# A change to a kernel

A Trainium2 kernel in Tile for eight cores. Each change is traced through the code before it is run; then its result is given, and at the end why.

## The reference

~~~python
import math
import jax, jax.numpy as jnp
from jax import lax
import numpy as np
D_MODEL = 1024
BATCH = 1
SEQ = 512
DEPTH = 2
HEAD_DIM = 64
N_HEADS_DSWA = 8
DSWA_GROUPS = ((128, 1), (512, 4), (2048, 16))
N_HEADS_DIFF = 4
DIFF_VDIM = 2 * HEAD_DIM
WIDTH_DSWA = N_HEADS_DSWA * HEAD_DIM
WIDTH_DIFF = N_HEADS_DIFF * DIFF_VDIM
MIX_WIDTH = WIDTH_DSWA + WIDTH_DIFF
IN_SPLITS = (WIDTH_DSWA,) * 4 + (WIDTH_DIFF,) * 4
IN_COLS = sum(IN_SPLITS)
ROPE_THETA = 500000.0
ROPE_DIM = HEAD_DIM // 4
PLE_DIM = 256
Q_BLOCK = 128
RMS_EPS = 1e-6
SUBLN_EPS = 1e-5
kernel_name = "hymba_dswa_diffattn_ple"
def rmsnorm(x, g, eps=RMS_EPS):
    xf = x.astype(jnp.float32)
    y = xf * lax.rsqrt(jnp.mean(xf * xf, axis=-1, keepdims=True) + eps)
    return (y * g.astype(jnp.float32)).astype(x.dtype)
def rope_partial(x, pos):
    half = ROPE_DIM // 2
    inv = jnp.power(ROPE_THETA, -jnp.arange(half, dtype=jnp.float32) * (2.0 / ROPE_DIM))
    ang = pos.astype(jnp.float32)[:, None] * inv[None, :]
    cos, sin = jnp.cos(ang), jnp.sin(ang)
    xr = x[..., :ROPE_DIM].astype(jnp.float32)
    x1, x2 = xr[..., :half], xr[..., half:]
    rot = jnp.concatenate([x1 * cos - x2 * sin, x2 * cos + x1 * sin], axis=-1).astype(x.dtype)
    return jnp.concatenate([rot, x[..., ROPE_DIM:]], axis=-1)
def dilated_window_group(q, k, v, window, dilation):
    b, h, s, dh = q.shape
    w = window // dilation
    unit = w * dilation
    sp = -(-s // unit) * unit
    L = sp // dilation
    nb = L // w
    def to_blocks(t):
        t = jnp.pad(t, ((0, 0), (0, 0), (0, sp - s), (0, 0)))
        t = t.reshape(b, h, L, dilation, dh).swapaxes(2, 3)
        return t.reshape(b, h, dilation, nb, w, dh)
    def with_prev(t):
        prev = jnp.pad(t[:, :, :, :-1], ((0, 0), (0, 0), (0, 0), (1, 0), (0, 0), (0, 0)))
        return jnp.concatenate([prev, t], axis=4)
    qb = to_blocks(q)
    kc = with_prev(to_blocks(k))
    vc = with_prev(to_blocks(v))
    sc = jnp.einsum('bhrnqd,bhrnkd->bhrnqk', qb, kc).astype(jnp.float32) * (dh ** -0.5)
    i = jnp.arange(w)[:, None]
    j = jnp.arange(2 * w)[None, :]
    dist = w + i - j
    band = (dist >= 0) & (dist <= w)
    mask = band[None] & ((jnp.arange(nb)[:, None, None] > 0) | (j >= w)[None])
    sc = jnp.where(mask, sc, -jnp.inf)
    m = jnp.max(sc, axis=-1, keepdims=True)
    e = jnp.exp(sc - m)
    den = jnp.sum(e, axis=-1)
    o = jnp.einsum('bhrnqk,bhrnkd->bhrnqd', e, vc.astype(jnp.float32)) / den[..., None]
    lse = m[..., 0] + jnp.log(den)
    def from_blocks(t):
        rest = t.shape[5:]
        t = t.reshape((b, h, dilation, L) + rest).swapaxes(2, 3)
        return t.reshape((b, h, sp) + rest)[:, :, :s]
    return from_blocks(o), from_blocks(lse)
def dilated_attention(q, k, v):
    outs, lses = [], []
    for window, dilation in DSWA_GROUPS:
        o, lse = dilated_window_group(q, k, v, window, dilation)
        outs.append(o)
        lses.append(lse)
    wts = jax.nn.softmax(jnp.stack(lses, axis=0), axis=0)
    return jnp.sum(wts[..., None] * jnp.stack(outs, axis=0), axis=0).astype(q.dtype)
def diff_attention(q, k, v, lam, lambda_init, subln_gain):
    b, h, _, s, dh = q.shape
    nq = s // Q_BLOCK
    qb = q.reshape(b, h, 2, nq, Q_BLOCK, dh).transpose(3, 0, 1, 2, 4, 5)
    kpos = jnp.arange(s)
    def block(args):
        qblk, idx = args
        qpos = idx * Q_BLOCK + jnp.arange(Q_BLOCK)
        sc = jnp.einsum('bhcqd,bhckd->bhcqk', qblk, k).astype(jnp.float32) * (dh ** -0.5)
        causal = kpos[None, :] <= qpos[:, None]
        pr = jax.nn.softmax(jnp.where(causal, sc, -jnp.inf), axis=-1)
        a = pr[:, :, 0] - lam * pr[:, :, 1]
        return jnp.einsum('bhqk,bhkd->bhqd', a.astype(v.dtype), v)
    o = lax.map(block, (qb, jnp.arange(nq)))
    o = o.transpose(1, 2, 0, 3, 4).reshape(b, h, s, DIFF_VDIM)
    return rmsnorm(o, subln_gain, SUBLN_EPS) * (1.0 - lambda_init)
def hybrid_layer(h, p_i, layer_idx, norm_gain, w_in, w_out, lq1, lk1, lq2, lk2,
                 subln_gain, ple_norm_gain, w_ple_gate, w_ple):
    b, s, _ = h.shape
    pos = jnp.arange(s)
    u = rmsnorm(h, norm_gain) @ w_in
    qa, ka, va, ga, qd, kd, vd, gd = jnp.split(u, list(np.cumsum(IN_SPLITS)[:-1]), axis=-1)
    def heads_a(t):
        return t.reshape(b, s, N_HEADS_DSWA, HEAD_DIM).transpose(0, 2, 1, 3)
    qa_h = rope_partial(heads_a(qa), pos)
    ka_h = rope_partial(heads_a(ka), pos)
    oa = dilated_attention(qa_h, ka_h, heads_a(va))
    oa = oa.transpose(0, 2, 1, 3).reshape(b, s, WIDTH_DSWA)
    def heads_b(t):
        return t.reshape(b, s, N_HEADS_DIFF, 2, HEAD_DIM).transpose(0, 2, 3, 1, 4)
    qd_h = rope_partial(heads_b(qd), pos)
    kd_h = rope_partial(heads_b(kd), pos)
    vd_h = vd.reshape(b, s, N_HEADS_DIFF, DIFF_VDIM).transpose(0, 2, 1, 3)
    lambda_init = 0.8 - 0.6 * math.exp(-0.3 * layer_idx)
    lam = (jnp.exp(jnp.sum(lq1.astype(jnp.float32) * lk1.astype(jnp.float32)))
           - jnp.exp(jnp.sum(lq2.astype(jnp.float32) * lk2.astype(jnp.float32)))
           + lambda_init)
    od = diff_attention(qd_h, kd_h, vd_h, lam, lambda_init, subln_gain)
    od = od.transpose(0, 2, 1, 3).reshape(b, s, WIDTH_DIFF)
    y = jnp.concatenate([oa * jax.nn.silu(ga), od * jax.nn.silu(gd)], axis=-1) @ w_out
    h = h + y
    gate = jax.nn.sigmoid(rmsnorm(h, ple_norm_gain) @ w_ple_gate)
    return h + (p_i @ w_ple) * gate
def setup_float32(seed: int = 0) -> dict:
    key = jax.random.key(0)
    ks = jax.random.split(key, 16)
    f32 = jnp.float32
    nrm = lambda k, shape, scale: jax.random.normal(k, shape, f32) * scale
    return {
        "x": nrm(ks[0], (BATCH, SEQ, D_MODEL), 1.0),
        "p": nrm(ks[1], (DEPTH, BATCH, SEQ, PLE_DIM), 1.0),
        "attn_norm_gain": 1.0 + nrm(ks[2], (DEPTH, D_MODEL), 0.02),
        "w_in": nrm(ks[3], (DEPTH, D_MODEL, IN_COLS), D_MODEL ** -0.5),
        "w_out": nrm(ks[4], (DEPTH, MIX_WIDTH, D_MODEL), MIX_WIDTH ** -0.5),
        "lambda_q1": nrm(ks[5], (DEPTH, HEAD_DIM), 0.1),
        "lambda_k1": nrm(ks[6], (DEPTH, HEAD_DIM), 0.1),
        "lambda_q2": nrm(ks[7], (DEPTH, HEAD_DIM), 0.1),
        "lambda_k2": nrm(ks[8], (DEPTH, HEAD_DIM), 0.1),
        "subln_gain": 1.0 + nrm(ks[9], (DEPTH, DIFF_VDIM), 0.02),
        "ple_norm_gain": 1.0 + nrm(ks[10], (DEPTH, D_MODEL), 0.02),
        "w_ple_gate": nrm(ks[11], (DEPTH, D_MODEL, D_MODEL), D_MODEL ** -0.5),
        "w_ple": nrm(ks[12], (DEPTH, PLE_DIM, D_MODEL), 0.5 * PLE_DIM ** -0.5),
        "final_norm_gain": 1.0 + nrm(ks[13], (D_MODEL,), 0.02),
    }
def reference_float32(x, p, attn_norm_gain, w_in, w_out, lambda_q1, lambda_k1, lambda_q2,
              lambda_k2, subln_gain, ple_norm_gain, w_ple_gate, w_ple, final_norm_gain):
    h = x
    for i in range(DEPTH):
        h = hybrid_layer(h, p[i], i, attn_norm_gain[i], w_in[i], w_out[i],
                         lambda_q1[i], lambda_k1[i], lambda_q2[i], lambda_k2[i],
                         subln_gain[i], ple_norm_gain[i], w_ple_gate[i], w_ple[i])
    return rmsnorm(h, final_norm_gain)
_drawn_inputs = setup_float32
def setup_float32(seed=0):
    import zlib
    import numpy as np
    out = dict(_drawn_inputs(seed))
    spreads = {}
    factors = {'attn_norm_gain': 3.275,
     'subln_gain': 6.817,
     'ple_norm_gain': 8.0,
     'final_norm_gain': 2.745}
    for name, (base, spread) in spreads.items():
        noise = np.random.default_rng([zlib.crc32(name.encode()), seed]).standard_normal(out[name].shape)
        drawn = base * np.exp(spread * noise) if base else spread * noise
        out[name] = __import__('jax').numpy.asarray(drawn.astype(out[name].dtype))
    for name, factor in factors.items():
        out[name] = (out[name] * factor).astype(out[name].dtype)
    return out
def setup_inputs():
    return {k: jnp.asarray(v).astype(jnp.bfloat16) for k, v in setup_float32(0).items()}
def reference(**inputs):
    out = reference_float32(**{k: v.astype(jnp.float32) for k, v in inputs.items()})
    return jax.tree.map(lambda v: v.astype(jnp.bfloat16), out)
~~~

## The kernel

This version passes the check below. Lines that stand in the diff are not repeated here, as marked.

~~~python
import math
import ml_dtypes
import numpy as np
import concourse.bass as bass
from concourse import mybir
BF = mybir.dt.bfloat16
HF = mybir.dt.float16
F32 = mybir.dt.float32
ACT = mybir.ActivationFunctionType
OP = mybir.AluOpType
AX = mybir.AxisListType
GROUPS = [list(range(8))]
S, D, L = 512, 1024, 2
NBF = ml_dtypes.bfloat16
def input_shard_spec():
    ax = ("core_a", "core_b", "hbm")
    return {"x": (None, ax, None), "p": (None, None, ax, None)}
def _log_scale():
    best = None
    for m in range(128, 256):
        a = np.float64(m) / 128.0
        b2, b3 = (np.float64(NBF(np.log(c) / a)) for c in (2.0, 3.0))
        err = max(abs(a * b2 - np.log(2.0)), abs(a * b3 - np.log(3.0)))
        if best is None or err < best[0]:
            best = (err, a, b2, b3)
    return best[1:]
def _constants():
    q = np.arange(128)[:, None]
    dist = 384 + q - np.arange(512)[None, :]
    count = (
        ((dist >= 0) & (dist <= 128)).astype(int)
        + ((dist >= 0) & (dist % 4 == 0))
        + ((dist >= 0) & (dist % 16 == 0))
    )
    alpha, b2, b3 = _log_scale()
    mask_a = np.select([count == 1, count == 2, count == 3], [0.0, b2, b3], -1e30)
    tri = np.where(np.arange(128)[None, :] <= q, 0.0, -1e30)
    eye = np.eye(128)
    rot = np.zeros((128, 128))
    inv = 500000.0 ** (-np.arange(8) * (2.0 / 16))
    ang = np.arange(S)[None, :] * inv[:, None]
    cos, sin = np.ones((128, S)), np.zeros((128, S))
    for b in (0, 64):
        for i in range(8):
            rot[b + i + 8, b + i] = -1.0
            rot[b + i, b + i + 8] = 1.0
        for o in (0, 8):
            cos[b + o : b + o + 8] = np.cos(ang)
            sin[b + o : b + o + 8] = np.sin(ang)
    cols = [eye, eye * alpha, rot, tri, mask_a]
    return np.concatenate(cols, axis=1).astype(NBF), np.concatenate([cos, sin], axis=1).astype(np.float16)
def kernel(tc, ins, outs):
    nc = tc.nc
    out = outs[0]
    c_bf, c_hf = _constants()
    const_d = nc.inline_tensor(c_bf, name="consts")
    trig_d = nc.inline_tensor(c_hf, name="trig")
    par = np.zeros((8, 128, 2), np.float32)
    for c in range(8):
        par[c, :, c % 2] = 1.0
    par_d = nc.inline_tensor(par, name="parity")
    with (
# ... lines 63 to 86 stand in the diff
        )
        nc.scalar.dma_start(
            out=gains[16:32, :], in_=ins["ple_norm_gain"].rearrange("l (k p) -> (l k) p", p=128)
        )
        nc.scalar.dma_start(
            out=gains[32:40, :], in_=ins["final_norm_gain"].rearrange("(k p) -> k p", p=128)
# ... lines 93 to 128 stand in the diff
        nc.vector.memset(ones_v[:], 1.0 / 128)
# ... lines 130 to 296 stand in the diff
                nc.scalar.activation(rv[:].rearrange("p h t -> p (h t)"), lnv[:], ACT.Exp, scale=-0.5)
                gg = sb.tile([128, 4, 64], F32, name="gg", tag="gg")
# ... lines 299 to 331 stand in the diff
~~~

## The check

Each version is built for the chip and then run in the instruction-level simulator with its race detector on. The run must end, and the outputs must be finite and agree with the reference within bounds. A version can fail by a data race, a semaphore race, a deadlock, NaN or inf, wrong values, a read of memory that it has not written, or a refusal by the build. The simulator fills memory that was never written with NaN and refuses most reads of bytes that still belong to an earlier tile. Tile gives a tile its slot at its first write; tiles of one tag take their slots in the order in which the code first writes them, while other ready work may be reordered; a deadlock over slots is found when the kernel is built.

## Change 1, to the kernel above

~~~diff
--- before.py
+++ after.py
@@ -63,24 +63,22 @@
         tc.sbuf_pool(name="w", bufs=1) as wp,
         tc.sbuf_pool(name="sb", bufs=1) as sb,
         tc.sbuf_pool(name="sm", bufs=4) as sm,
-        tc.psum_pool(name="acc", bufs=1) as pacc,
-        tc.psum_pool(name="ps", bufs=4) as pps,
+        tc.psum_pool(name="o", bufs=1) as po_,
+        tc.psum_pool(name="s", bufs=3) as ps_,
+        tc.psum_pool(name="t", bufs=3) as pt_,
     ):
         pid = nc.partition_id()
         odd = pid % 2
+        def ps(shape, dt=F32, name="s"):
+            return ps_.tile(shape, dt, name=name, tag="s")
+        def pt(shape, dt=F32, name="t"):
+            return pt_.tile(shape, dt, name=name, tag="t")
         xo = wp.tile([64, D], BF, name="xo")
         nc.sync.dma_start(out=xo[:], in_=ins["x"][0])
         cst = wp.tile([128, 1024], BF, name="cst")
         nc.scalar.dma_start(out=cst[:], in_=const_d[:, :])
-        trig = wp.tile([128, 1024], HF, name="trig")
-        nc.scalar.dma_start(out=trig[:], in_=trig_d[:, :])
         eye, aeye, rot, tri = (cst[:, 128 * i : 128 * i + 128] for i in range(4))
         mask_a = cst[:, 512:1024]
-        cos, sin = trig[:, 0:512], trig[:, 512:1024]
-        parity = wp.tile([128, 2], F32, name="parity")
-        nc.sync.dma_start(
-            out=parity[:], in_=par_d[bass.ds(pid, 1)].rearrange("a p c -> (a p) c")
-        )
         gains = wp.tile([42, 128], BF, name="gains")
         nc.scalar.dma_start(
             out=gains[0:16, :], in_=ins["attn_norm_gain"].rearrange("l (k p) -> (l k) p", p=128)
@@ -93,36 +91,49 @@
         )
         nc.scalar.dma_start(out=gains[40:42, 0:64], in_=ins["subln_gain"][:, 64:128])
         nc.scalar.dma_start(out=gains[40:42, 64:128], in_=ins["subln_gain"][:, 0:64])
-        wq, wv, wg, wo, wpg, wpl = [], [], [], [], [], []
-        for l in range(L):
-            w64 = ins["w_in"][l].rearrange("(k p) (g c) -> p k g c", p=128, c=64)
-            q_ = wp.tile([128, 8, 4, 64], BF, name=f"wq{l}")
+        wq = [wp.tile([128, 8, 4, 64], BF, name=f"wq{l}") for l in range(L)]
+        wv = [wp.tile([128, 8, 192], BF, name=f"wv{l}") for l in range(L)]
+        wg = [wp.tile([128, 8, 128], BF, name=f"wg{l}") for l in range(L)]
+        wo = [wp.tile([128, 8, D], BF, name=f"wo{l}") for l in range(L)]
+        wpg = [wp.tile([128, 8, D], BF, name=f"wpg{l}") for l in range(L)]
+        wpl = [wp.tile([128, 2, D], BF, name=f"wpl{l}") for l in range(L)]
+        w64 = [ins["w_in"][l].rearrange("(k p) (g c) -> p k g c", p=128, c=64) for l in range(L)]
+        def gate(ap):
+            nc.gpsimd.memset(ap, 0.0)
+        def head_cols(l, g):
+            return w64[l][:, :, bass.ds(g, 1), :].rearrange("p k g c -> p k (g c)")
+        def load_q(l):
             for i, seg in enumerate((0, 4, 1, 5)):
-                nc.sync.dma_start(out=q_[:, :, i, :], in_=w64[:, :, bass.ds(8 * seg + pid, 1), :].rearrange("p k g c -> p k (g c)"))
-            v_ = wp.tile([128, 8, 192], BF, name=f"wv{l}")
+                nc.sync.dma_start(out=wq[l][:, :, i, :], in_=head_cols(l, 8 * seg + pid))
+        def load_vg(l):
             for i, g in enumerate((16 + pid, 49 + pid - odd, 48 + pid - odd)):
-                nc.sync.dma_start(out=v_[:, :, 64 * i : 64 * i + 64], in_=w64[:, :, bass.ds(g, 1), :].rearrange("p k g c -> p k (g c)"))
-            g_ = wp.tile([128, 8, 128], BF, name=f"wg{l}")
+                nc.sync.dma_start(out=wv[l][:, :, 64 * i : 64 * i + 64], in_=head_cols(l, g))
             for i, g in enumerate((24 + pid + 32 * odd, 56 + pid - 32 * odd)):
-                nc.sync.dma_start(out=g_[:, :, 64 * i : 64 * i + 64], in_=w64[:, :, bass.ds(g, 1), :].rearrange("p k g c -> p k (g c)"))
-            o_ = wp.tile([128, 8, D], BF, name=f"wo{l}")
+                nc.sync.dma_start(out=wg[l][:, :, 64 * i : 64 * i + 64], in_=head_cols(l, g))
+        def load_out(l):
+            nc.sync.dma_start(out=wpl[l][:], in_=ins["w_ple"][l].rearrange("(k p) c -> p k c", p=128))
             src = ins["w_out"][l].rearrange("(k p) c -> p k c", p=128)
-            nc.sync.dma_start(out=o_[:, 0:4, :], in_=src[:, 0:4, :])
-            nc.sync.dma_start(out=o_[0:64, 4:8, :], in_=src[64:128, 4:8, :])
-            nc.sync.dma_start(out=o_[64:128, 4:8, :], in_=src[0:64, 4:8, :])
-            pg_ = wp.tile([128, 8, D], BF, name=f"wpg{l}")
+            for k in range(4):
+                nc.sync.dma_start(out=wo[l][:, k, :], in_=src[:, k, :])
+            for k in range(4, 8, 2):
+                nc.sync.dma_start(out=wo[l][0:64, k : k + 2, :], in_=src[64:128, k : k + 2, :])
+                nc.sync.dma_start(out=wo[l][64:128, k : k + 2, :], in_=src[0:64, k : k + 2, :])
             src = ins["w_ple_gate"][l].rearrange("(k p) c -> p k c", p=128)
-            nc.sync.dma_start(out=pg_[:, 0:4, :], in_=src[:, 0:4, :])
-            nc.sync.dma_start(out=pg_[:, 4:8, :], in_=src[:, 4:8, :])
-            pl_ = wp.tile([128, 2, D], BF, name=f"wpl{l}")
-            nc.sync.dma_start(out=pl_[:], in_=ins["w_ple"][l].rearrange("(k p) c -> p k c", p=128))
-            for lst, t in zip((wq, wv, wg, wo, wpg, wpl), (q_, v_, g_, o_, pg_, pl_)):
-                lst.append(t)
+            for k in range(8):
+                nc.sync.dma_start(out=wpg[l][:, k, :], in_=src[:, k, :])
+        load_q(0)
+        trig = wp.tile([128, 1024], HF, name="trig")
+        nc.scalar.dma_start(out=trig[:], in_=trig_d[:, :])
+        cos, sin = trig[:, 0:512], trig[:, 512:1024]
+        parity = wp.tile([128, 2], F32, name="parity")
+        nc.sync.dma_start(
+            out=parity[:], in_=par_d[bass.ds(pid, 1)].rearrange("a p c -> (a p) c")
+        )
         po = wp.tile([64, L, 256], BF, name="po")
-        nc.scalar.dma_start(out=po[:], in_=ins["p"].rearrange("l b s d -> s (l b) d"))
+        nc.sync.dma_start(out=po[:], in_=ins["p"].rearrange("l b s d -> s (l b) d"))
         lamv = wp.tile([128, 4, L, 64], BF, name="lamv")
         for i, n in enumerate(("lambda_q1", "lambda_k1", "lambda_q2", "lambda_k2")):
-            nc.scalar.dma_start(out=lamv[:, i], in_=ins[n][:, :].unsqueeze(0).to_broadcast([128, L, 64]))
+            nc.sync.dma_start(out=lamv[:, i], in_=ins[n][:, :].unsqueeze(0).to_broadcast([128, L, 64]))
         ones_d = wp.tile([128, 128], BF, name="ones_d")
         nc.vector.memset(ones_d[:], 1.0 / D)
         ones_v = wp.tile([128, 128], BF, name="ones_v")
@@ -130,167 +141,232 @@
         eps = wp.tile([128, 2], F32, name="eps")
         nc.vector.memset(eps[:, 0:1], 1e-6)
         nc.vector.memset(eps[:, 1:2], 1e-5)
-        gt_ps = pps.tile([128, 42], BF, name="gt_ps", tag="ps")
+        nc.scalar.preload_act_table_set("natural_log_exp_and_others")
+        xt_ps = ps([128, 8, 64], BF)
+        for k in range(8):
+            nc.tensor.transpose(xt_ps[:, k, :], xo[:, 128 * k : 128 * k + 128], eye[0:64, 0:64])
+        h = wp.tile([128, 8, 64], F32, name="h0")
+        nc.vector.tensor_copy(out=h[:], in_=xt_ps[:])
+        gt_ps = pt([128, 42], BF)
         nc.tensor.transpose(gt_ps[:], gains[:], eye[0:42, 0:42])
         gt = wp.tile([128, 42], F32, name="gt")
         nc.vector.tensor_copy(out=gt[:], in_=gt_ps[:])
-        prod = wp.tile([128, 2, L, 64], F32, name="prod")
-        nc.vector.tensor_tensor(out=prod[:], in0=lamv[:, 0::2], in1=lamv[:, 1::2], op=OP.mult)
-        lsum = wp.tile([128, 2, L], F32, name="lsum")
-        nc.vector.tensor_reduce(out=lsum[:], in_=prod[:], axis=AX.X, op=OP.add)
-        lexp = wp.tile([128, 2, L], F32, name="lexp")
-        nc.scalar.activation(lexp[:], lsum[:], ACT.Exp)
-        nlam = wp.tile([128, L], F32, name="nlam")
-        nc.vector.tensor_tensor(out=nlam[:], in0=lexp[:, 1], in1=lexp[:, 0], op=OP.subtract)
-        sgain = wp.tile([128, L], F32, name="sgain")
-        for l in range(L):
-            li = 0.8 - 0.6 * math.exp(-0.3 * l)
-            nc.vector.tensor_scalar_add(nlam[:, l : l + 1], nlam[:, l : l + 1], -li)
-            nc.vector.tensor_scalar_mul(sgain[:, l : l + 1], gt[:, 40 + l : 41 + l], 1.0 - li)
-        pt_ps = pps.tile([128, L, 2, 64], BF, name="pt_ps", tag="ps")
-        for l in range(L):
-            for k in range(2):
-                nc.tensor.transpose(pt_ps[:, l, k, :], po[:, l, 128 * k : 128 * k + 128], eye[0:64, 0:64])
-        pt = wp.tile([128, L, 2, 64], BF, name="pt")
-        nc.vector.tensor_copy(out=pt[:], in_=pt_ps[:])
-        xt_ps = pps.tile([128, 8, 64], BF, name="xt_ps", tag="ps")
-        for k in range(8):
-            nc.tensor.transpose(xt_ps[:, k, :], xo[:, 128 * k : 128 * k + 128], eye[0:64, 0:64])
-        h = wp.tile([128, 8, 64], F32, name="h0")
-        nc.scalar.copy(h[:], xt_ps[:])
-        hn_all = [wp.tile([128, 8, 8, 64], HF, name=f"hn_all{l}") for l in range(L)]
+        hn_all = [wp.tile([128, 2, 8, 4, 64], HF, name=f"hn_all{l}") for l in range(L)]
         mix_in = [wp.tile([128, 8, 2, 64], HF, name=f"mix_in{l}") for l in range(L)]
         fin_all = wp.tile([64, 8, D], BF, name="fin_all")
-        def rstd(src, n):
-            sq = sb.tile([128, 8, 64], BF, name="sq", tag="sq")
-            nc.scalar.activation(sq[:], src[:], ACT.Square)
-            ms = pps.tile([128, 64], F32, name="ms", tag="ps")
-            for k in range(8):
+        def bc4(ap):
+            return ap.unsqueeze(1).to_broadcast([128, 4, 64])
+        def col4(col):
+            return gt[:, col : col + 4].unsqueeze(2).to_broadcast([128, 4, 64])
+        def squares(sq, src, hh):
+            nc.scalar.activation(sq[:, 4 * hh : 4 * hh + 4], src[:, 4 * hh : 4 * hh + 4], ACT.Square)
+        def mean_sq(ms, sq, hh):
+            for k in range(4 * hh, 4 * hh + 4):
                 nc.tensor.matmul(ms[:], lhsT=ones_d[:], rhs=sq[:, k, :], start=k == 0, stop=k == 7)
+        def rsqrt(ms):
             ln = sm.tile([128, 64], F32, name="ln", tag="ln")
             nc.scalar.activation(ln[:], ms[:], ACT.Ln, bias=eps[:, 0:1])
             r = sm.tile([128, 64], F32, name="r", tag="r")
             nc.scalar.activation(r[:], ln[:], ACT.Exp, scale=-0.5)
             return r
-        def bc8(ap):
-            return ap.unsqueeze(1).to_broadcast([128, 8, 64])
-        def gained(src, col):
+        def normed(src, col, dt=HF):
+            sq = sb.tile([128, 8, 64], BF, name="sq", tag="sq")
             hg = sb.tile([128, 8, 64], F32, name="hg", tag="hg")
-            nc.vector.tensor_tensor(out=hg[:], in0=src[:], in1=gt[:, col : col + 8].unsqueeze(2).to_broadcast([128, 8, 64]), op=OP.mult)
-            return hg
-        def normed(src, col, name, dt=HF):
-            r = rstd(src, name)
-            hg = gained(src, col)
             hn = sb.tile([128, 8, 64], dt, name="hn", tag="hn")
-            nc.vector.tensor_tensor(out=hn[:], in0=hg[:], in1=bc8(r[:]), op=OP.mult)
-            return hn
+            ms = pt([128, 64])
+            for hh in range(2):
+                squares(sq, src, hh)
+                mean_sq(ms, sq, hh)
+            for hh in range(2):
+                ks = slice(4 * hh, 4 * hh + 4)
+                nc.vector.tensor_tensor(out=hg[:, ks], in0=src[:, ks], in1=col4(col + 4 * hh), op=OP.mult)
+            r = rsqrt(ms)
+            for hh in range(2):
+                ks = slice(4 * hh, 4 * hh + 4)
+                nc.vector.tensor_tensor(out=hn[:, ks], in0=hg[:, ks], in1=bc4(r[:]), op=OP.mult)
+                yield hn[:, ks]
         with tc.collective(
             replica_groups=GROUPS,
             shared_outs=[t[:] for t in (*hn_all, *mix_in, fin_all)],
-            sems=5,
+            sems=8,
         ) as cc:
             for l in range(L):
-                hn = normed(h, 8 * l, f"a{l}")
                 A = hn_all[l]
-                cc.remote_dma_broadcast_einops(
-                    A[:].rearrange("p r k t -> p r (k t)"), hn[:].rearrange("p k t -> p (k t)"),
-                    remote_sem=cc.sems[2 * l], repeat="R p f -> S p R f",
-                )
-                cc.wait_inc(cc.sems[2 * l], 16, acquire=[A[:]])
-                e_ps = pps.tile([128, 8, 64], F32, name="e_ps", tag="ps")
-                for m in range(8):
-                    for k in range(2):
-                        nc.tensor.matmul(e_ps[:, m, :], lhsT=wpl[l][:, k, 128 * m : 128 * m + 128], rhs=pt[:, l, k, :], start=k == 0, stop=k == 1)
-                e = sb.tile([128, 8, 64], F32, name="e", tag="e")
-                nc.scalar.mul(e[:], e_ps[:], 0.5)
-                rots = []
-                for j, sc in ((0, 0.125), (2, 1.0)):
-                    ps = pacc.tile([128, 512], F32, name=f"qk{j}", tag=f"p{j}")
-                    for k in range(8):
-                        nc.tensor.matmul(ps[:], lhsT=wq[l][:, k, j : j + 2, :], rhs=A[:, :, k, :], start=k == 0, stop=k == 7)
+                for hh, part in enumerate(normed(h, 8 * l)):
+                    cc.remote_dma_broadcast_einops(
+                        A[:, hh].rearrange("p r k t -> p r (k t)"), part.rearrange("p k t -> p (k t)"),
+                        remote_sem=cc.sems[3 * l + hh], repeat="R p f -> S p R f",
+                    )
+                nc.scalar.preload_act_table_set("exp_and_others")
+                if l == 0:
+                    gate(wv[0][:, 0, 0:1])
+                    load_vg(0)
+                else:
+                    gate(wpl[l][:, 0, 0:1])
+                load_out(l)
+                if l == 0:
+                    prod = wp.tile([128, 2, L, 64], F32, name="prod")
+                    nc.vector.tensor_tensor(out=prod[:], in0=lamv[:, 0::2], in1=lamv[:, 1::2], op=OP.mult)
+                    lsum = wp.tile([128, 2, L], F32, name="lsum")
+                    nc.vector.tensor_reduce(out=lsum[:], in_=prod[:], axis=AX.X, op=OP.add)
+                    lexp = wp.tile([128, 2, L], F32, name="lexp")
+                    nc.scalar.activation(lexp[:], lsum[:], ACT.Exp)
+                    nlam = wp.tile([128, L], F32, name="nlam")
+                    nc.vector.tensor_tensor(out=nlam[:], in0=lexp[:, 1], in1=lexp[:, 0], op=OP.subtract)
+                    sgain = wp.tile([128, L], F32, name="sgain")
+                    for i in range(L):
+                        li = 0.8 - 0.6 * math.exp(-0.3 * i)
+                        nc.vector.tensor_scalar_add(nlam[:, i : i + 1], nlam[:, i : i + 1], -li)
+                        nc.vector.tensor_scalar_mul(sgain[:, i : i + 1], gt[:, 40 + i : 41 + i], 1.0 - li)
+                    pt_ps = ps([128, L, 2, 64], BF)
+                    for i in range(L):
+                        for k in range(2):
+                            nc.tensor.transpose(pt_ps[:, i, k, :], po[:, i, 128 * k : 128 * k + 128], eye[0:64, 0:64])
+                    ptok = wp.tile([128, L, 2, 64], BF, name="ptok")
+                    nc.vector.tensor_copy(out=ptok[:], in_=pt_ps[:])
+                at = sb.tile([128, 8, 8, 64], HF, name="at", tag="at")
+                qk = [ps([128, 512]) for _ in range(2)]
+                for hh in range(2):
+                    cc.wait_inc(cc.sems[3 * l + hh], 16, acquire=[A[:, hh]])
+                    nc.vector.tensor_copy(out=at[:, 4 * hh : 4 * hh + 4], in_=A[:, hh].rearrange("p r k t -> p k r t"))
+                    for j in range(2):
+                        for k in range(4):
+                            kk = 4 * hh + k
+                            nc.tensor.matmul(qk[j][:], lhsT=wq[l][:, kk, 2 * j : 2 * j + 2, :], rhs=A[:, hh, :, k, :], start=kk == 0, stop=kk == 7)
+                vps = po_.tile([128, 4, 256], F32, name="vps", tag="o")
+                def v_proj(bs):
+                    for b in bs:
+                        for k in range(8):
+                            nc.tensor.matmul(vps[:, b, 0:192], lhsT=at[:, k, 2 * b : 2 * b + 2, :], rhs=wv[l][:, k, :], start=k == 0, stop=k == 7)
+                rots, raws = [], []
+                for j, sc in ((0, 0.125), (1, 1.0)):
                     raw = sb.tile([128, 512], HF, name="raw", tag=f"raw{j}")
-                    nc.scalar.mul(raw[:], ps[:], sc)
-                    rps = pps.tile([128, 512], F32, name="rps", tag="ps")
+                    nc.scalar.mul(raw[:], qk[j][:], sc)
+                    raws.append(raw)
+                for j in range(2):
+                    raw = raws[j]
+                    rps = ps([128, 512])
                     nc.tensor.matmul(rps[:], lhsT=rot, rhs=raw[:], start=True, stop=True)
+                    u = sb.tile([128, 512], HF, name="ropeu", tag="ropeu", bufs=2)
+                    nc.vector.tensor_tensor(out=u[:], in0=raw[:], in1=cos, op=OP.mult)
                     t = sb.tile([128, 512], HF, name="ropet", tag="ropet", bufs=2)
                     nc.vector.tensor_tensor(out=t[:], in0=rps[:], in1=sin, op=OP.mult)
-                    u = sb.tile([128, 512], HF, name="ropeu", tag="ropeu", bufs=2)
-                    nc.vector.tensor_tensor(out=u[:], in0=raw[:], in1=cos, op=OP.mult)
                     rr = sb.tile([128, 512], HF, name="roped", tag=f"roped{j}")
                     nc.vector.tensor_tensor(out=rr[:], in0=u[:], in1=t[:], op=OP.add)
                     rots.append(rr)
+                    v_proj((2 * j, 2 * j + 1))
                 qt, kt = rots
-                vps = pacc.tile([128, 4, 256], F32, name="vps", tag="pv")
-                at = sb.tile([128, 8, 8, 64], HF, name="at", tag="at", bufs=1)
-                for k in range(0, 8, 4):
-                    nc.vector.tensor_copy(out=at[:, k : k + 4], in_=A[:, :, k : k + 4, :].rearrange("p r k t -> p k r t"))
-                for b in range(4):
-                    for k in range(8):
-                        nc.tensor.matmul(vps[:, b, 0:192], lhsT=at[:, k, 2 * b : 2 * b + 2, :], rhs=wv[l][:, k, :], start=k == 0, stop=k == 7)
+                vd = sb.tile([128, 4, 128], HF, name="vd", tag="vd")
+                nc.scalar.copy(vd[:], vps[:, :, 64:192])
+                seq = [(i, u_) for i in (3, 2, 1, 0) for u_ in (1, 0)]
+                sps, nms, prs, dens, tpss, ptrs = {}, {}, {}, {}, {}, {}
+                def scores(j):
+                    i, u_ = seq[j]
+                    n = 128 * (i + 1)
+                    rows = slice(64 * u_, 64 * u_ + 64)
+                    s_ = sps[j] = ps([128, 512])
+                    nc.tensor.matmul(s_[:, 0:n], lhsT=qt[rows, 128 * i : n], rhs=kt[rows, 0:n], start=True, stop=u_ == 1)
+                    if u_ == 0:
+                        nc.tensor.matmul(s_[:, 0:n], lhsT=aeye, rhs=mask_a[:, 512 - n : 512], start=False, stop=True)
+                    else:
+                        nc.tensor.matmul(s_[:, n - 128 : n], lhsT=eye, rhs=tri, start=False, stop=True, skip_group_check=True)
+                def softmax(j):
+                    i, u_ = seq[j]
+                    n = 128 * (i + 1)
+                    nm = sm.tile([128, 1], F32, name="nm", tag="nm")
+                    nc.vector.tensor_reduce(out=nm[:], in_=sps[j][:, 0:n], axis=AX.X, op=OP.max, negate=True)
+                    pr = prs[j] = sb.tile([128, 512], HF, name="pr", tag="pr", bufs=4)
+                    den = dens[j] = sm.tile([128, 1], F32, name="den", tag="den")
+                    nc.scalar.activation(pr[:, 0:n], sps[j][:, 0:n], ACT.Exp, bias=nm[:], accum_out=den[:])
+                def transposed(j):
+                    i, u_ = seq[j]
+                    rd = sm.tile([128, 1], F32, name="rd", tag="rd")
+                    nc.vector.reciprocal(rd[:], dens[j][:])
+                    dg = sm.tile([128, 128], HF, name="dg", tag="dg")
+                    nc.vector.tensor_scalar_mul(dg[:], eye, rd[:])
+                    tp = tpss[j] = pt([128, 4, 128])
+                    for b in range(i + 1):
+                        nc.tensor.matmul(tp[:, b, :], lhsT=prs[j][:, 128 * b : 128 * b + 128], rhs=dg[:], start=True, stop=True)
+                def evac(j):
+                    i, u_ = seq[j]
+                    pr_t = ptrs[j] = sb.tile([128, 4, 128], HF, name="ptr", tag="ptr", bufs=4)
+                    if j in (0, 3, 5, 6):
+                        nc.scalar.copy(pr_t[:, 0 : i + 1], tpss[j][:, 0 : i + 1])
+                    else:
+                        nc.vector.tensor_copy(out=pr_t[:, 0 : i + 1], in_=tpss[j][:, 0 : i + 1])
+                send = sb.tile([128, 8, 2, 64], HF, name="send", tag="send")
+                def values(j):
+                    i, u_ = seq[j]
+                    v_ = vd if u_ else va
+                    for b in range(i + 1):
+                        nc.tensor.matmul(ops_[:, u_, 128 * i : 128 * i + 128], lhsT=v_[:, b, :], rhs=ptrs[j][:, b, :], start=b == 0, stop=b == i)
+                    if i % 2 == 0:
+                        o_v = ops_[:, u_, 128 * i : 128 * i + 256].rearrange("p (r t) -> p r t", r=4)
+                        gr = slice(2 * i, 2 * i + 4)
+                        if u_ == 0:
+                            nc.vector.scalar_tensor_tensor(out=send[:, gr, 1, :], in0=o_v, scalar=0.5, in1=sg[:].rearrange("p (r t) -> p r t", r=8)[:, gr], op0=OP.mult, op1=OP.mult)
+                        else:
+                            nc.scalar.copy(send[:, gr, 0, :], o_v)
+                for j in range(3):
+                    scores(j)
+                softmax(0)
+                softmax(1)
                 va = sb.tile([128, 4, 128], HF, name="va", tag="va")
                 for j in range(2):
                     nc.vector.tensor_scalar(out=va[:, :, 64 * j : 64 * j + 64], in0=vps[:, :, 0:64], scalar1=parity[:, j : j + 1], scalar2=parity[:, 1 - j : 2 - j], op0=OP.mult, op1=OP.add)
-                vd = sb.tile([128, 4, 128], HF, name="vd", tag="vd")
-                nc.scalar.copy(vd[:], vps[:, :, 64:192])
-                gps = pacc.tile([128, 512], F32, name="gps", tag="p0")
+                gps = pt([128, 512])
                 for k in range(8):
-                    nc.tensor.matmul(gps[:], lhsT=wg[l][:, k, :], rhs=A[:, :, k, :], start=k == 0, stop=k == 7)
-                th = sb.tile([128, 512], F32, name="th", tag="th")
-                nc.scalar.activation(th[:], gps[:], ACT.Tanh, scale=0.5)
-                sg = sb.tile([128, 512], F32, name="sg", tag="sg")
-                nc.vector.scalar_tensor_tensor(out=sg[:], in0=th[:], scalar=1.0, in1=gps[:], op0=OP.add, op1=OP.mult)
-                send = sb.tile([128, 8, 2, 64], HF, name="send", tag="send")
-                for u_ in range(2):
-                    rows = slice(64 * u_, 64 * u_ + 64)
-                    v_ = va if u_ == 0 else vd
-                    ops_ = pacc.tile([128, 512], F32, name="ops", tag="p2")
-                    for i in range(4):
-                        n = 128 * (i + 1)
-                        sps = pps.tile([128, 512], F32, name="sps", tag="ps")
-                        nc.tensor.matmul(sps[:, 0:n], lhsT=qt[rows, 128 * i : n], rhs=kt[rows, 0:n], start=True, stop=u_ == 1)
-                        if u_ == 0:
-                            nc.tensor.matmul(sps[:, 0:n], lhsT=aeye, rhs=mask_a[:, 512 - n : 512], start=False, stop=True)
-                        else:
-                            nc.tensor.matmul(sps[:, n - 128 : n], lhsT=eye, rhs=tri, start=False, stop=True, skip_group_check=True)
-                        nm = sm.tile([128, 1], F32, name="nm", tag="nm")
-                        nc.vector.tensor_reduce(out=nm[:], in_=sps[:, 0:n], axis=AX.X, op=OP.max, negate=True)
-                        pr = sb.tile([128, 512], HF, name="pr", tag="pr", bufs=3)
-                        den = sm.tile([128, 1], F32, name="den", tag="den")
-                        nc.scalar.activation(pr[:, 0:n], sps[:, 0:n], ACT.Exp, bias=nm[:], accum_out=den[:])
-                        rd = sm.tile([128, 1], F32, name="rd", tag="rd")
-                        nc.vector.reciprocal(rd[:], den[:])
-                        dg = sm.tile([128, 128], HF, name="dg", tag="dg")
-                        nc.vector.tensor_scalar_mul(dg[:], eye, rd[:])
-                        tps = pps.tile([128, 4, 128], F32, name="tps", tag="ps")
-                        for j in range(i + 1):
-                            nc.tensor.matmul(tps[:, j, :], lhsT=pr[:, 128 * j : 128 * j + 128], rhs=dg[:], start=True, stop=True)
-                        ptr = sb.tile([128, 4, 128], HF, name="ptr", tag="ptr", bufs=3)
-                        if i % 2:
-                            nc.scalar.copy(ptr[:, 0 : i + 1], tps[:, 0 : i + 1])
-                        else:
-                            nc.vector.tensor_copy(out=ptr[:, 0 : i + 1], in_=tps[:, 0 : i + 1])
-                        for j in range(i + 1):
-                            nc.tensor.matmul(ops_[:, 128 * i : n], lhsT=v_[:, j, :], rhs=ptr[:, j, :], start=j == 0, stop=j == i)
-                    o_v = ops_[:].rearrange("p (r t) -> p r t", r=8)
-                    if u_ == 0:
-                        nc.vector.scalar_tensor_tensor(out=send[:, :, 1, :], in0=o_v, scalar=0.5, in1=sg[:].rearrange("p (r t) -> p r t", r=8), op0=OP.mult, op1=OP.mult)
-                    else:
-                        nc.scalar.copy(send[:, :, 0, :], o_v)
+                    nc.tensor.matmul(gps[:], lhsT=wg[l][:, k, :], rhs=A[:, k // 4, :, k % 4, :], start=k == 0, stop=k == 7)
+                ops_ = po_.tile([128, 2, 512], F32, name="ops", tag="o")
+                for j in range(8):
+                    transposed(j)
+                    if j + 3 < 8:
+                        scores(j + 3)
+                    if j + 2 < 8:
+                        softmax(j + 2)
+                    if j == 0:
+                        th = sb.tile([128, 512], F32, name="th", tag="th")
+                        nc.scalar.activation(th[:], gps[:], ACT.Tanh, scale=0.5)
+                        sg = sb.tile([128, 512], F32, name="sg", tag="sg")
+                    evac(j)
+                    if j == 1:
+                        nc.vector.scalar_tensor_tensor(out=sg[:], in0=th[:], scalar=1.0, in1=gps[:], op0=OP.add, op1=OP.mult)
+                    if j:
+                        values(j - 1)
+                values(7)
                 M = mix_in[l]
                 cc.remote_dma_broadcast_einops(
                     M[:].rearrange("p r a t -> p r (a t)"), send[:].rearrange("p r a t -> p r (a t)"),
-                    remote_sem=cc.sems[2 * l + 1], rearrange="R p S f -> S p R f",
+                    remote_sem=cc.sems[3 * l + 2], rearrange="R p S f -> S p R f",
                 )
-                cc.wait_inc(cc.sems[2 * l + 1], 16, acquire=[M[:]])
+                nc.scalar.preload_act_table_set("natural_log_exp_and_others")
+                if l + 1 < L:
+                    gate(wq[l + 1][:, 0, 0, 0:1])
+                    load_q(l + 1)
+                    load_vg(l + 1)
+                e_ps = ps([128, 8, 64])
+                for m in range(8):
+                    for k in range(2):
+                        nc.tensor.matmul(e_ps[:, m, :], lhsT=wpl[l][:, k, 128 * m : 128 * m + 128], rhs=ptok[:, l, k, :], start=k == 0, stop=k == 1)
+                e = sb.tile([128, 8, 64], F32, name="e", tag="e")
+                nc.vector.tensor_scalar_mul(e[:], e_ps[:], 0.5)
+                cc.wait_inc(cc.sems[3 * l + 2], 16, acquire=[M[:]])
+                od = sb.tile([128, 4, 64], F32, name="od", tag="od")
+                nc.vector.scalar_tensor_tensor(out=od[:], in0=M[:, 1::2, 0, :], scalar=nlam[:, l : l + 1], in1=M[:, 0::2, 0, :], op0=OP.mult, op1=OP.add)
                 mix = sb.tile([128, 8, 64], HF, name="mix", tag="mix")
                 nc.gpsimd.tensor_copy(out=mix[0:64, 0:4, :], in_=M[0:64, 0::2, 1, :])
-                nc.gpsimd.tensor_copy(out=mix[64:128, 0:4, :], in_=M[64:128, 1::2, 1, :])
-                od = sb.tile([128, 4, 64], F32, name="od", tag="od")
-                nc.vector.scalar_tensor_tensor(out=od[:], in0=M[:, 1::2, 0, :], scalar=nlam[:, l : l + 1], in1=M[:, 0::2, 0, :], op0=OP.mult, op1=OP.add)
+                nc.vector.tensor_copy(out=mix[64:128, 0:4, :], in_=M[64:128, 1::2, 1, :])
                 osq = sb.tile([128, 4, 64], BF, name="osq", tag="osq")
                 nc.scalar.activation(osq[:], od[:], ACT.Square)
-                vs = pps.tile([128, 256], F32, name="vs", tag="ps")
+                yps = ps([128, 8, 64])
+                def out_proj(ks, ms_):
+                    for m in ms_:
+                        for k in ks:
+                            nc.tensor.matmul(yps[:, m, :], lhsT=wo[l][:, k, 128 * m : 128 * m + 128], rhs=mix[:, k, :], start=k == 0, stop=k % 4 == 3, skip_group_check=k >= 4)
+                out_proj(range(4), range(4))
+                vs = pt([128, 256])
                 nc.tensor.matmul(vs[:], lhsT=ones_v[:], rhs=osq[:].rearrange("p h t -> p (h t)"), start=True, stop=True)
+                out_proj(range(4), range(4, 8))
                 lnv = sb.tile([128, 256], F32, name="lnv", tag="lnv")
                 nc.scalar.activation(lnv[:], vs[:], ACT.Ln, bias=eps[:, 1:2])
                 rv = sb.tile([128, 4, 64], F32, name="rv", tag="rv")
@@ -299,33 +375,49 @@
                 nc.vector.scalar_tensor_tensor(out=gg[0:64], in0=od[0:64], scalar=sgain[0:64, l : l + 1], in1=M[0:64, 1::2, 1, :], op0=OP.mult, op1=OP.mult)
                 nc.vector.scalar_tensor_tensor(out=gg[64:128], in0=od[64:128], scalar=sgain[64:128, l : l + 1], in1=M[64:128, 0::2, 1, :], op0=OP.mult, op1=OP.mult)
                 nc.vector.tensor_tensor(out=mix[:, 4:8, :], in0=gg[:], in1=rv[:], op=OP.mult)
-                yps = pps.tile([128, 8, 64], F32, name="yps", tag="ps")
-                for m in range(8):
-                    for k in range(8):
-                        nc.tensor.matmul(yps[:, m, :], lhsT=wo[l][:, k, 128 * m : 128 * m + 128], rhs=mix[:, k, :], start=k == 0, stop=k == 7)
+                out_proj(range(4, 8), range(8))
                 h1 = sb.tile([128, 8, 64], F32, name="h1", tag="h1")
-                nc.vector.tensor_tensor(out=h1[:], in0=yps[:], in1=h[:], op=OP.add)
                 hg = sb.tile([128, 8, 64], BF, name="hgb", tag="hgb")
-                nc.vector.tensor_tensor(out=hg[:], in0=h1[:], in1=gt[:, 16 + 8 * l : 24 + 8 * l].unsqueeze(2).to_broadcast([128, 8, 64]), op=OP.mult)
-                r = rstd(h1, f"p{l}")
-                zps = pps.tile([128, 8, 64], F32, name="zps", tag="ps")
-                for m in range(8):
-                    for k in range(8):
-                        nc.tensor.matmul(zps[:, m, :], lhsT=wpg[l][:, k, 128 * m : 128 * m + 128], rhs=hg[:, k, :], start=k == 0, stop=k == 7)
+                sq = sb.tile([128, 8, 64], BF, name="sq", tag="sq")
+                ms = pt([128, 64])
+                zps = ps([128, 8, 64])
+                for hh in range(2):
+                    ks = slice(4 * hh, 4 * hh + 4)
+                    nc.vector.tensor_tensor(out=h1[:, ks], in0=yps[:, ks], in1=h[:, ks], op=OP.add)
+                    nc.vector.tensor_tensor(out=hg[:, ks], in0=h1[:, ks], in1=col4(16 + 8 * l + 4 * hh), op=OP.mult)
+                    squares(sq, h1, hh)
+                    for m in range(8):
+                        for k in range(4 * hh, 4 * hh + 4):
+                            nc.tensor.matmul(zps[:, m, :], lhsT=wpg[l][:, k, 128 * m : 128 * m + 128], rhs=hg[:, k, :], start=k == 0, stop=k % 4 == 3, skip_group_check=k >= 4)
+                        if m % 4 == 3 and hh == 1:
+                            if m == 3:
+                                mean_sq(ms, sq, 0)
+                                mean_sq(ms, sq, 1)
+                r = rsqrt(ms)
+                nc.scalar.preload_act_table_set("exp_and_others")
+                h2 = sb.tile([128, 8, 64], F32, name="h2", tag="h2", bufs=2)
                 z = sb.tile([128, 8, 64], F32, name="z", tag="z")
-                nc.vector.tensor_tensor(out=z[:], in0=zps[:], in1=bc8(r[:]), op=OP.mult)
                 tz = sb.tile([128, 8, 64], F32, name="tz", tag="tz")
-                nc.scalar.activation(tz[:], z[:], ACT.Tanh, scale=0.5)
-                f = sb.tile([128, 512], F32, name="f", tag="f")
-                nc.vector.scalar_tensor_tensor(out=f[:], in0=tz[:].rearrange("p k t -> p (k t)"), scalar=1.0, in1=e[:].rearrange("p k t -> p (k t)"), op0=OP.add, op1=OP.mult)
-                h = sb.tile([128, 8, 64], F32, name="h2", tag="h2", bufs=2)
-                nc.vector.tensor_tensor(out=h[:].rearrange("p k t -> p (k t)"), in0=h1[:].rearrange("p k t -> p (k t)"), in1=f[:], op=OP.add)
-            hn = normed(h, 32, "f", BF)
-            fps = pps.tile([64, D], BF, name="fps", tag="ps")
-            for k in range(8):
-                nc.tensor.transpose(fps[:, 128 * k : 128 * k + 128], hn[:, k, :], eye)
+                f = sb.tile([128, 8, 64], F32, name="f", tag="f")
+                for hh in range(2):
+                    ks = slice(4 * hh, 4 * hh + 4)
+                    nc.vector.tensor_tensor(out=z[:, ks], in0=zps[:, ks], in1=bc4(r[:]), op=OP.mult)
+                    nc.scalar.activation(tz[:, ks], z[:, ks], ACT.Tanh, scale=0.5)
+                nc.scalar.preload_act_table_set("natural_log_exp_and_others")
+                for hh in range(2):
+                    ks = slice(4 * hh, 4 * hh + 4)
+                    nc.vector.scalar_tensor_tensor(out=f[:, ks], in0=tz[:, ks], scalar=1.0, in1=e[:, ks], op0=OP.add, op1=OP.mult)
+                    nc.vector.tensor_tensor(out=h2[:, ks], in0=h1[:, ks], in1=f[:, ks], op=OP.add)
+                h = h2
             fo = wp.tile([64, D], BF, name="fo")
-            nc.vector.tensor_copy(out=fo[:], in_=fps[:])
-            cc.remote_dma_broadcast_einops(fin_all[:], fo[:], remote_sem=cc.sems[4], repeat="R p f -> S p R f")
-            cc.wait_inc(cc.sems[4], 16, acquire=[fin_all[:]])
-        nc.sync.dma_start(out=out[0].rearrange("(r p) d -> p r d", p=64), in_=fin_all[:])
+            for hh, part in enumerate(normed(h, 32, BF)):
+                fps = ps([64, 512], BF)
+                for k in range(4):
+                    nc.tensor.transpose(fps[:, 128 * k : 128 * k + 128], part[:, k, :], eye)
+                cols = slice(512 * hh, 512 * hh + 512)
+                (nc.scalar.copy if hh else nc.vector.tensor_copy)(fo[:, cols], fps[:])
+                cc.remote_dma_broadcast_einops(fin_all[:, :, cols], fo[:, cols], remote_sem=cc.sems[6 + hh], repeat="R p f -> S p R f")
+            for hh in range(2):
+                cols = slice(512 * hh, 512 * hh + 512)
+                cc.wait_inc(cc.sems[6 + hh], 16, acquire=[fin_all[:, :, cols]])
+                (nc.scalar if hh else nc.sync).dma_start(out=out[0].rearrange("(r p) d -> p r d", p=64)[:, :, cols], in_=fin_all[:, :, cols])
~~~

### Trace

1. The hunks in order.
- Pools: `acc`/`ps` become `o` (1 slot), `s` (3) and `t` (3).
- Loads: trig, parity, po and lamv move. The weight loads become functions, and one-element `gate` memsets precede some of them.
- Setup: `h` comes from `xt_ps` by a vector copy, `hn_all` becomes `[128, 2, 8, 4, 64]`, and `normed` is a generator that yields two halves.
- Collective: 8 semaphores; the broadcast of `hn` is split in two.
- Layer body: `qk` accumulates over two halves, `v_proj` is interleaved with rope, and attention is a software pipeline over `seq`.
- Output projection: `out_proj` runs in two halves of k on one `yps`; `zps` likewise; `mean_sq` is split.
- Tail: z, tanh, f, h2 and the final broadcast go in halves.

2. PSUM space. `vps` is [128,4,256] fp32, 4096 bytes, two banks. `ops` is [128,2,512] fp32, also two. One `o` slot takes 2, `s` takes 3 and `t` takes 3: eight banks, which is exactly what the memory has.

3. SBUF. The visible `wp` tiles come to about 144 KB (weights 92,160 bytes, shared outputs 36,864, the rest about 15,000). `sb` is about 57,900 bytes with `pr` and `ptr` at 4 buffers, and `sm` about 3,200. The sum, near 205,000, is roughly 8 KB below the usable 208 KiB. Growth is about 2 KiB.

4. Can the `s` slots lock? `qk[0]`, `qk[1]` and the first `rps` take three. The second `rps` needs `qk[0]`, released by `nc.scalar.mul(raw[:], qk[j][:], sc)`, which comes earlier in the code. `scores(0..2)` then fill three, and `scores(3)` at j=0 needs `sps[0]`, read by `softmax(0)`, already written. At j=4, `scores(7)` needs the slot of `sps[4]`; `softmax(4)` was written at j=2. No cycle.

5. The `t` slots: `gps`, then `tp0` and `tp1`. `tp2` at j=2 needs one of these slots: that of `tp0`, read by `evac(0)`, or that of `gps`, whose last reader is the `sg` instruction under `if j == 1`. `tp3` needs another of these slots, and their readers are written before it. The `o` slot passes from `vps` to `ops_` after the `vd` and `va` reads, both ahead of `values(0)` at j=1. These close too.

6. Buffers of the pipeline. At j=0 `softmax(2)` is written while `dens[0]` is being consumed: three live against four. `pr` has 4 and `ptr` has 4, with `values(j-1)` one step behind. Enough.

7. Semaphores. Layer 0 uses 0, 1 and 2; layer 1 uses 3, 4 and 5; the tail uses 6 and 7. Each is waited on once at 16 with its own half as `acquire`. No index is reused, so no other increment fills a wait.

8. Layout. `A[:, hh]` as `p r (k t)` has 256 columns per rank, matching `part` at 4×64. The `at` copy maps `p r k t` to `p k r t` into k slots 4hh..4hh+3. `gps` reads `A[:, k // 4, :, k % 4, :]`. For k=5 that is half 1, slot 1: right.

9. Weights. `gate(wv[0][:, 0, 0:1])` and the DMA over it touch the same tile, and Tile orders that overlap; the DMA overwrites the zero. `load_q(0)` is called at the top, `load_vg(0)` and `load_out(0)` in layer 0, and `load_q(1)` and `load_vg(1)` at its end. `load_out(1)` comes in layer 1. Every weight has a writer before its first read. `ptok`, `nlam` and `sgain` are made at l=0 before use.

10. Accumulation groups sharing a bank. `vps`: b=0 and b=1 share a bank, but each runs k=0..7 to its end before the next b starts. `ops_`: u=1 and u=0 are separate banks, and each (i, u) group runs to its end. `e_ps`: each m finishes both k. `qk[0]` and `qk[1]` are separate tiles. All complete.

11. Does `yps` keep that property? It is `[128, 8, 64]` fp32, 2048 bytes: one bank holding eight groups. The call `out_proj(range(4), range(4))` runs m=0 with k=0..3, `start=k == 0`, then m=1 with k=0..3, and so on; the second call does m=4..7. Each m's k=0 matmul has `start` set. The Trainium skill (PSUM — Partial Sum Buffer) states that such a first matmul clears the written bits of the whole 2 KiB bank in the quadrants written, keeping the data. After m=0, columns 0..63 have set bits; m=1, k=0 clears them and sets only 64..127. After m=7, only columns 448..511 are set.

12. Then `out_proj(range(4, 8), range(8))` at m=0, k=4 has start False. Its bits are clear, so by that page it overwrites: the k=0..3 partial is lost, and k=5..7 add to k=4 alone. A middle trip, m=4, goes the same way. At m=7 the bits are still set, so it adds properly. Seven of the eight blocks keep only k=4..7, so the `mix[:, 0:4]` part (the dilated heads) vanishes from `y` there. `skip_group_check=k >= 4` concerns a check and restores no bit. The old loop ran all eight k for one m before the next start.

13. `zps` repeats the pattern. At hh=0, m=0..7 each begin with `start` at k=0; at hh=1, k=4..7 overwrite for m=0..6, and the gate logits lose half their contraction. `mean_sq` writes a different bank (`ms`), with a single start at k=0 and k=4..7 following in the same columns, so that one is right.

14. Is the loss visible? `h1 = yps + h` carries it into both layers, and the final norm does not undo a missing half of a projection. Every number stays finite: the overwritten data is a real product, and no unwritten column is read.

15. Weighing. The slots, semaphores, layout and load order close. The `yps` loss happens on every schedule, because the matmuls run in order on one engine and the starts lie between the two halves; `zps` adds to it. No race or NaN precedes it. What the group check does beyond the skip is not printed; with `stop=k % 4 == 3` each first half is closed before the next start, so a refusal is less likely. The forecast is finite outputs that miss the reference.

Verdict before the run: it gives wrong values (chance of passing: 10 in 100).

### Result

The version gave wrong values.

~~~text
AssertionError: relative error 8.381876e-01 > 2e-2
assert 0.8381876218068379 < 0.02
~~~

## Trying a fix

Steps 11 to 13 found it: 8.381876e-01 is an aggregate above 2e-2, and the eight `start` matmuls in the one bank of `yps`, repeated in `zps`, explain wrong but finite values. A repair must preserve both k halves; one bank for each half lets every m group finish and leaves no group check skipped.

~~~diff
--- before.py
+++ after.py
@@ -359,9 +359,9 @@
                 osq = sb.tile([128, 4, 64], BF, name="osq", tag="osq")
                 nc.scalar.activation(osq[:], od[:], ACT.Square)
-                yps = ps([128, 8, 64])
+                yps = [ps([128, 8, 64]) for _ in range(2)]
                 def out_proj(ks, ms_):
                     for m in ms_:
                         for k in ks:
-                            nc.tensor.matmul(yps[:, m, :], lhsT=wo[l][:, k, 128 * m : 128 * m + 128], rhs=mix[:, k, :], start=k == 0, stop=k % 4 == 3, skip_group_check=k >= 4)
+                            nc.tensor.matmul(yps[k // 4][:, m, :], lhsT=wo[l][:, k, 128 * m : 128 * m + 128], rhs=mix[:, k, :], start=k % 4 == 0, stop=k % 4 == 3)
                 out_proj(range(4), range(4))
                 vs = pt([128, 256])
@@ -376,18 +376,19 @@
                 nc.vector.scalar_tensor_tensor(out=gg[64:128], in0=od[64:128], scalar=sgain[64:128, l : l + 1], in1=M[64:128, 0::2, 1, :], op0=OP.mult, op1=OP.mult)
                 nc.vector.tensor_tensor(out=mix[:, 4:8, :], in0=gg[:], in1=rv[:], op=OP.mult)
+                h1 = sb.tile([128, 8, 64], F32, name="h1", tag="h1")
+                nc.vector.tensor_tensor(out=h1[:], in0=yps[0][:], in1=h[:], op=OP.add)
                 out_proj(range(4, 8), range(8))
-                h1 = sb.tile([128, 8, 64], F32, name="h1", tag="h1")
                 hg = sb.tile([128, 8, 64], BF, name="hgb", tag="hgb")
                 sq = sb.tile([128, 8, 64], BF, name="sq", tag="sq")
                 ms = pt([128, 64])
-                zps = ps([128, 8, 64])
+                zps = [ps([128, 8, 64]) for _ in range(2)]
                 for hh in range(2):
                     ks = slice(4 * hh, 4 * hh + 4)
-                    nc.vector.tensor_tensor(out=h1[:, ks], in0=yps[:, ks], in1=h[:, ks], op=OP.add)
+                    nc.vector.tensor_tensor(out=h1[:, ks], in0=yps[1][:, ks], in1=h1[:, ks], op=OP.add)
                     nc.vector.tensor_tensor(out=hg[:, ks], in0=h1[:, ks], in1=col4(16 + 8 * l + 4 * hh), op=OP.mult)
                     squares(sq, h1, hh)
                     for m in range(8):
                         for k in range(4 * hh, 4 * hh + 4):
-                            nc.tensor.matmul(zps[:, m, :], lhsT=wpg[l][:, k, 128 * m : 128 * m + 128], rhs=hg[:, k, :], start=k == 0, stop=k % 4 == 3, skip_group_check=k >= 4)
+                            nc.tensor.matmul(zps[hh][:, m, :], lhsT=wpg[l][:, k, 128 * m : 128 * m + 128], rhs=hg[:, k, :], start=k % 4 == 0, stop=k % 4 == 3)
                         if m % 4 == 3 and hh == 1:
                             if m == 3:
@@ -402,5 +403,7 @@
                 for hh in range(2):
                     ks = slice(4 * hh, 4 * hh + 4)
-                    nc.vector.tensor_tensor(out=z[:, ks], in0=zps[:, ks], in1=bc4(r[:]), op=OP.mult)
+                    nc.vector.tensor_copy(out=z[:, ks], in_=zps[0][:, ks])
+                    nc.vector.tensor_tensor(out=z[:, ks], in0=zps[1][:, ks], in1=z[:, ks], op=OP.add)
+                    nc.vector.tensor_tensor(out=z[:, ks], in0=z[:, ks], in1=bc4(r[:]), op=OP.mult)
                     nc.scalar.activation(tz[:, ks], z[:, ks], ACT.Tanh, scale=0.5)
                 nc.scalar.preload_act_table_set("natural_log_exp_and_others")
~~~

Each `m` group now runs its four matmuls to the end before the next `start`, and the vector adds join the halves with one PSUM input each. The three `s` slots hold `e_ps` and both `yps` tiles; `zps[0]` follows the read into `e`, and `zps[1]` follows the first `h1` add, so no cycle forms. PSUM stays at eight banks and SBUF does not grow. What remains is a second fault hidden by the first. Chance of passing: 88 in 100.

The patched version passed the check.

The run confirms that two banks per projection, with every group closed before the next `start`, bring the outputs within bounds; the patched version was not run on a chip. It cures the fault and keeps both split projections. It gives up a second `s` slot for each and adds vector instructions. The `yps` and `zps` hunks were not tested separately. "leaves no group check skipped" holds only for these projections: the `tri` matmul keeps `skip_group_check=True`.

## Why change 1 failed

The rule, stated by the Trainium skill (PSUM — Partial Sum Buffer) and followed by the simulator: a matmul with `start` clears the written bits of the whole 2 KiB bank in the quadrants it writes, and a later matmul without it overwrites where the bit is clear. The earlier kernel was protected by running all eight k of one m before the next `start`. A chip would be harmed too: the page gives the rule as measured on trn2, wrong sums with no error.

The trace in hindsight. Steps 11 and 12 decided the verdict, and step 13 found the second place, `zps`.

One step is false and one is loose. Step 7 says each semaphore is waited on "with its own half as `acquire`". That holds for indices 0, 1, 3, 4, 6 and 7; indices 2 and 5 (`cc.sems[3 * l + 2]`) acquire the whole `M[:]`. Step 9 puts `load_q(1)` and `load_vg(1)` at the end of layer 0; they stand after the broadcast of `send` and before the output projection, which is still ahead of their first read. Neither changes the verdict.

The first result settles step 15's doubt: the groups were not refused. It also shows that the SBUF tiles summed in step 3 fit. The patched version passed with the slots, semaphores, layout and load order otherwise unchanged, so none of these hid a second fault that the check finds.

To carry over. When an accumulation loop is split so that several column groups of one PSUM bank stay open, list every `start` issued in that bank before a group's last matmul; any one after the group's own start that writes the same quadrants discards its partial sum.
